# A change to a kernel

A Trainium2 kernel in raw Bass. Each change is traced through the code before it is run; then its result is given, and at the end why.

## The inputs

From the reference program:

~~~python
D_MODEL = 2048
BATCH = 1
SEQ = 128
DEPTH = 1
DEC_BATCH = 1
DEC_SEQ = 512
PAST_LEN = 256
GRID_W = 64
N_HEADS = 16
N_KV_HEADS = 4
HEAD_DIM = 128
Q_GROUP = N_HEADS // N_KV_HEADS
ATTN_WIDTH = N_HEADS * HEAD_DIM
KV_WIDTH = N_KV_HEADS * HEAD_DIM
WINDOW = 128
BLOCK = 128
CONV_WIDTH = D_MODEL // 2
CONV_KERNEL = 31
N_EXPERTS = 16
D_EXPERT = D_MODEL // 2
EC_FACTOR = 2
ROPE_BASE = 10000.0
EPS = 1e-6
N_MOD = 6
NEG = -1e30
SPLITS = (2 * CONV_WIDTH,
          2 * CONV_WIDTH + ATTN_WIDTH,
          2 * CONV_WIDTH + ATTN_WIDTH + KV_WIDTH,
          2 * CONV_WIDTH + ATTN_WIDTH + 2 * KV_WIDTH,
          2 * CONV_WIDTH + ATTN_WIDTH + 2 * KV_WIDTH + D_MODEL)
IN_COLS = 2 * CONV_WIDTH + ATTN_WIDTH + 2 * KV_WIDTH + 2 * D_MODEL
kernel_name = "hybrid_diffusion_conformer_swa_ec_step"
_drawn_inputs = setup_inputs
def setup_inputs(seed: int = 0) -> dict:
    key = jax.random.key(seed)
    ks = jax.random.split(key, 32)
    f32 = jnp.float32
    nrm = lambda k, shp, s: jax.random.normal(k, shp, f32) * s
    D = D_MODEL
    return {
        "x_prompt": nrm(ks[0], (BATCH, SEQ, D), 1.0),
        "x_sample": nrm(ks[1], (DEC_BATCH, DEC_SEQ, D), 1.0),
        "c": nrm(ks[2], (DEC_BATCH, D), 1.0),
        "cache_k": nrm(ks[3], (DEC_BATCH, DEPTH, PAST_LEN, N_KV_HEADS, HEAD_DIM), 1.0),
        "cache_v": nrm(ks[4], (DEC_BATCH, DEPTH, PAST_LEN, N_KV_HEADS, HEAD_DIM), 1.0),
        "c_ctx": nrm(ks[5], (D,), 1.0),
        "w_ada": nrm(ks[6], (DEPTH, D, N_MOD * D), 0.5 * D ** -0.5),
        "b_ada": nrm(ks[7], (DEPTH, N_MOD * D), 0.01),
        "norm1_g": 1.0 + nrm(ks[8], (DEPTH, D), 0.01),
        "w_in": nrm(ks[9], (DEPTH, D, IN_COLS), D ** -0.5),
        "conv_dw": nrm(ks[10], (DEPTH, CONV_KERNEL, CONV_WIDTH), CONV_KERNEL ** -0.5),
        "conv_dw_b": nrm(ks[11], (DEPTH, CONV_WIDTH), 0.01),
        "conv_ln_g": 1.0 + nrm(ks[12], (DEPTH, CONV_WIDTH), 0.01),
        "conv_ln_b": nrm(ks[13], (DEPTH, CONV_WIDTH), 0.01),
        "w_conv_out": nrm(ks[14], (DEPTH, CONV_WIDTH, D), CONV_WIDTH ** -0.5),
        "attn_sink": nrm(ks[15], (DEPTH, N_HEADS), 0.5),
        "w_attn_out": nrm(ks[16], (DEPTH, ATTN_WIDTH, D), ATTN_WIDTH ** -0.5),
        "w_out": nrm(ks[17], (DEPTH, D, D), D ** -0.5),
        "norm2_g": 1.0 + nrm(ks[18], (DEPTH, D), 0.01),
        "w_router": nrm(ks[19], (DEPTH, D, N_EXPERTS), D ** -0.5),
        "b_router": nrm(ks[20], (DEPTH, N_EXPERTS), 0.01),
        "w_exp_gate": nrm(ks[21], (DEPTH, N_EXPERTS, D, D_EXPERT), D ** -0.5),
        "w_exp_up": nrm(ks[22], (DEPTH, N_EXPERTS, D, D_EXPERT), D ** -0.5),
        "w_exp_down": nrm(ks[23], (DEPTH, N_EXPERTS, D_EXPERT, D), D_EXPERT ** -0.5),
        "final_norm_g": 1.0 + nrm(ks[24], (D,), 0.01),
    }
def setup_inputs(seed=0):
    import zlib
    import numpy as np
    out = dict(_drawn_inputs(seed))
    spreads = {}
    factors = {'cache_k': 6.151,
     'cache_v': 5.115,
     'b_ada': 4.327,
     'norm1_g': 5.971,
     'conv_dw_b': 8.0,
     'conv_ln_g': 8.0,
     'conv_ln_b': 8.0,
     'attn_sink': 8.0,
     'norm2_g': 8.0,
     'b_router': 8.0,
     'final_norm_g': 5.661}
    for name, (base, spread) in spreads.items():
        noise = np.random.default_rng([zlib.crc32(name.encode()), seed]).standard_normal(out[name].shape)
        drawn = base * np.exp(spread * noise) if base else spread * noise
        out[name] = __import__('jax').numpy.asarray(drawn.astype(out[name].dtype))
    for name, factor in factors.items():
        out[name] = (out[name] * factor).astype(out[name].dtype)
    return out
~~~

## The kernel

This version passes the check below. Parts that the changes do not touch are left out, as marked.

~~~python
import concourse.bass as bass
from concourse import mybir
from concourse.alu_op_type import AluOpType as ALU
F32 = mybir.dt.float32
F32R = mybir.dt.float32r
ACT = mybir.ActivationFunctionType
AX = mybir.AxisListType.X
ds = bass.ds
D = 2048
KT = D // 128
NL = 512
NC = 128
N = NL + NC
PAST = 256
NH, NKV, HD = 16, 4, 128
GROUP = NH // NKV
CW = D // 2
CT = CW // 128
TAPS = 31
PAD = TAPS // 2
NE = 16
FT = (D // 2) // 128
CAPL, CAPC = 2 * NL // NE, 2 * NC // NE
CAP = CAPL + CAPC
EPS = 1e-6
SCALE = HD ** -0.5
NEG = -1e30
HALF = N // 2
ZW = PAD + NL + 2 * PAD + NC + PAD
CO = ZW - 2 * PAD
UNIT = 2048
RAW, SPL = 4, 2
A1, QN, GN, SN, TN, CN, ON = 2 * KT, 24, 16, 32, 16, 8, 16
ADA = 6 * KT
U = 4
US = 8
G_Q = A1
G_G = G_Q + QN
G_S = G_G + GN
G_T = G_S + 3 * SN
G_C = G_T + TN
G_O = G_C + CN
G_E = G_O + ON
CREDIT = SPL
SLOTS = 2 * CAP
LAT0 = (0, SLOTS - CAPL)
CTX0 = (CAPL, CAP)
AHEAD = 3
PHASES = (KT, KT, FT, FT)
PIECES = sum(PHASES)
BODIES = NE // 4
BODY_PIECES, BODY_SCATTERS, BODY_INNERS = 4 * PIECES, 4 * 2 * KT, 4 * 2
OLD_ITEMS = 7
BODY_TURNS = 2 * (4 + KT // 2 + 4)
class Step:
    def __init__(self):
        self.pair = self.piece = self.scatter = self.turn = self.turned = self.slots_done = self.inner = self.outer = 0
        self.what = None
    def now(self, *what):
        self.what = what
        return self
def raw_use(first, stride, body, i, k):
    at = first + stride * k
    return at % RAW, at // RAW + i * (body * stride // RAW)
def build(nc, a, out):
    def sem(name):
        return nc.alloc_semaphore(name)
    base = 16512
    X0 = base
# ... lines 70 to 74 left out
    def at(name, shape, dtype, offset):
        offset = (offset + 31) // 32 * 32
        names[name] = nc.alloc_sbuf_tensor_at(name, shape, dtype, offset=offset)
        size = 4
        for x in shape[1:]:
            size *= x
        assert offset + size <= Z0, (name, offset + size)
        return names[name], offset + size
    hhi, o = at("hhi", [128, KT, N], F32R, X0)
    hlo, o = at("hlo", [128, KT, N], F32R, o)
    raw, o = at("raw", [128, RAW, UNIT], F32, R0)
# ... lines 86 to 88 left out
    SMALL = o
    mod, o = at("mod", [128, ADA, 2], F32, o)
    bada, o = at("bada", [128, ADA], F32, o)
    cond, o = at("cond", [128, KT, 2], F32, o)
# ... lines 93 to 99 left out
    ident, o = at("ident", [128, 128], F32, o)
    ones, o = at("ones", [128, 128], F32, o)
    mx, o = at("mx", [128, 2], F32, o)
    nm, o = at("nm", [128, 1], F32, o)
    dn, o = at("dn", [128, 3], F32, o)
    rd, o = at("rd", [128, 2], F32, o)
    brt, o = at("brt", [16, 1], F32, o)
    gates, o = at("gates", [128, 4], F32, o)
    xin, o = at("xin", [128, KT, N], F32, Y0)
    t1, o = at("t1", [128, N], F32, o)
    t2, o = at("t2", [128, N], F32, o)
    t3, o = at("t3", [128, N], F32, o)
    t4, o = at("t4", [128, N], F32, o)
    rstd, o = at("rstd", [128, N], F32, o)
    assert o <= SMALL
    zt, o = at("zt", [128, CT, ZW], F32, Y0)
    ctmp, o = at("ctmp", [128, CO], F32, o)
    ktg, o = at("ktg", [128, N + PAST], F32, o)
    vg, o = at("vg", [128, (N + PAST) // 128, HD], F32, o)
    qh, o = at("qh", [128, 2, N], F32, o)
    sm, o = at("sm", [128, 384], F32, o)
    pe_, o = at("pexp", [128, 640], F32, o)
    pn, o = at("pn", [128, 640], F32, o)
    pt_sb, o = at("pt_sb", [128, 640], F32, o)
    ao, o = at("ao", [128, 2, 128], F32, o)
    th, o = at("th", [128, 2, N], F32, o)
    mask, o = at("mask", [128, 384], F32, o)
    assert o <= SMALL, (o, SMALL)
    cost, o = at("cost", [128, N], F32, Y0)
    sint, o = at("sint", [128, N], F32, o)
    ra, o = at("ra", [128, N], F32, o)
    rb, o = at("rb", [128, N], F32, o)
    rbs, o = at("rbs", [128, N], F32, o)
    ro, o = at("ro", [128, N], F32, o)
# ... lines 134 to 138 left out
    ahi, o = at("ahi", [128, CT, N], F32R, Y0 + CT * ZW * 4)
    gl, o = at("gl", [128, 2, N], F32, o)
    att4, _ = at("att4", [128, 4, N], F32, o - 2 * N * 4)
    mo, o = at("mo", [128, 2, N], F32, o)
    lt1, o = at("lt1", [128, N], F32, o)
    lt2, o = at("lt2", [128, N], F32, o)
    assert o <= SMALL, (o, SMALL)
    ls1, _ = at("ls1", [128, 672], F32, Y0 + CT * ZW * 4)
    ls2, _ = at("ls2", [128, 672], F32, Y0 + CT * ZW * 4 + 2688)
    ls3, _ = at("ls3", [128, 672], F32, Y0 + CT * ZW * 4 + 2 * 2688)
    lq, _ = at("lq", [128, 2, 672], F32, Y0 + CT * ZW * 4 + 3 * 2688)
    xr, o = at("xr", [128, KT, N], F32, Y0)
    YE = o
    sq, o = at("sq", [128, N], F32, YE)
    ssum, o = at("ssum", [128, N], F32, o)
    e1, o = at("e1", [128, N], F32, o)
    e2, o = at("e2", [128, N], F32, o)
    e3, o = at("e3", [128, N], F32, o)
    h2t, o = at("h2t", [128, 1, N], F32, o)
    assert o <= SMALL, (o, SMALL)
    h2, o = at("h2", [128, 5, D], F32, X0)
    xhi, o = at("xhi", [128, 2, KT, SLOTS], F32R, o)
    xlo, o = at("xlo", [128, 2, KT, SLOTS], F32R, o)
    assert o <= R0
    ehi, o = at("ehi", [128, AHEAD, 1024], F32R, S0)
    elo, o = at("elo", [128, AHEAD, 1024], F32R, o)
    hthi, o = at("hthi", [128, FT, 128], F32R, o)
    zeros, _ = at("zeros", [128, 1024], F32, o)
# ... lines 167 to 172 left out
    PW = o
    wr, _ = at("wr", [128, KT, NE], F32, S0)
# ... lines 175 to 188 left out
    pu = nc.alloc_psum_tensor("pu", [128, 4, 512], F32)
    ps = nc.alloc_psum_tensor("ps", [128, 2, 512], F32)
    pt = nc.alloc_psum_tensor("pt", [128, 2, 512], F32)
    def dr(name, shape):
        return nc.dram_tensor(name, shape, F32).ap()
# ... lines 194 to 197 left out
    mx_d = dr("mixed_a", [KT, 128, N])
    raw_loaded = [sem(f"raw_loaded{i}") for i in range(RAW)]
    raw_freed = [sem(f"raw_freed{i}") for i in range(RAW)]
    hi_ready, lo_ready = sem("hi_ready"), sem("lo_ready")
    dense_mm = sem("dense_mm")
    psum_free = [sem("psum_free0"), sem("psum_free1")]
    ada_read = sem("ada_read")
    small_loaded = sem("small_loaded")
    x_loaded = [sem(f"x_loaded{i}") for i in range(4)]
    const_made = sem("const_made")
    cond_ready = sem("cond_ready")
    sq_made, sq_summed = sem("sq_made"), sem("sq_summed")
    norm_mm, norm_t, norm_sq = sem("norm_mm"), sem("norm_t"), sem("norm_sqrt")
    vec_done = sem("vec_done")
# ... lines 212 to 251 left out
    SEGS = [(0, 0, 0, HALF), (HALF, 1, 0, NL - HALF), (NL, 1, NL - HALF, HALF)]
    def att_steps():
        return [(h, j) for h in range(GROUP) for j in range(NL // 128 + 1)]
    STEPS = att_steps()
    NS = len(STEPS)
    CUT = [NS * k // US for k in range(US + 1)]
# ... lines 258 to 261 left out
        at_ = Step()
# ... lines 263 to 298 left out
    def keys_of(j):
        lo, hi = max(0, j - 1), min(NL // 128, j + 2)
        return lo, hi
    def sync_program(sp):
        def load(src, slot, use, first=False):
            if not first:
                sp.wait_ge(raw_freed[slot], 2 * use)
            sp.dma_start(raw[:, slot, :], src).then_inc(raw_loaded[slot], 16)
        for k in range(RAW):
            load(a["w_ada"][k], k, 0, first=True)
# ... lines 309 to 329 left out
    def pool_program(pool):
        def settle():
            pool.sem_inc(pool_passed, 1)
        pool.memset(ident[:, :], 0.0).then_inc(const_made, 1)
        pool.memset(ones[:, :], 1.0 / D).then_inc(const_made, 1)
        pool.wait_ge(const_made, 2)
        pool.affine_select(out=ident[:, :], in_=ident[:, :], compare_op=ALU.not_equal, fill=1.0, base=0,
                           pattern=[[-1, 128]], channel_multiplier=1).then_inc(const_made, 1)
        for dst, name in ((cond, "cond"), (bada, "b_ada"), (norms, "norms"), (taps, "taps"), (convp, "convp"),
                          (sinks, "sinks")):
            pool.dma_start(dst[:], a[name]).then_inc(small_loaded, 16)
        pool.dma_start(brt[:, :], a["b_router"]).then_inc(small_loaded, 16)
        for c in range(4):
            pool.dma_start(xin[:, 4 * c:4 * c + 4, :], a["x"][:, 4 * c:4 * c + 4, :]).then_inc(x_loaded[c], 16)
# ... lines 344 to 347 left out
        def store_v(n):
            pool.wait_ge(v_read, n + 1)
            pool.dma_start(out["v"][n], vst[:, NL:N]).then_inc(vx_stored, 16)
            pool.wait_ge(v_tok, n + 1)
            pool.dma_start(v_d[n], vtk[:, :].rearrange("p (t d) -> p t d", d=HD)).then_inc(v_stored, 16)
        def rotate(n, dst, state=None):
            pool.wait_ge(rope_b, n + 1)
            settle()
            for q in range(4):
                s = q ^ 1
                pool.dma_start(rbs[32 * q:32 * q + 32, :], rb[32 * s:32 * s + 32, :]).then_inc(rope_swapped, 16)
            pool.wait_ge(rope_out, n + 1)
            settle()
            pool.dma_start(dst, ro[:, :]).then_inc(rope_stored, 16)
            if state is not None:
                pool.dma_start(state, ro[:, NL:N]).then_inc(rope_stored, 16)
# ... lines 364 to 369 left out
        def load_group(i):
            pool.wait_ge(rope_stored, 16 * (2 * NKV + NH))
            pool.wait_ge(v_stored, 16 * NKV)
            pool.wait_ge(att_pv, NS * i)
            settle()
            pool.dma_start(ktg[:, 0:N], kT_d[i]).then_inc(kv_loaded, 16)
            pool.dma_start(ktg[:, N:N + PAST], a["cache_k"][i]).then_inc(kv_loaded, 16)
            pool.dma_start(vg[:, 0:5, :], v_d[i]).then_inc(kv_loaded, 16)
            pool.dma_start(vg[:, 5:7, :], a["cache_v"][i]).then_inc(kv_loaded, 16)
        def load_q(i, h):
            pool.wait_ge(att_qk, NS * i + 5 * h + 5)
            settle()
            pool.dma_start(qh[:, h % 2, :], qT_d[i * GROUP + h]).then_inc(q_loaded[h % 2], 16)
# ... lines 383 to 401 left out
        def gate_load(m, which):
            pool.dma_start(gl[:, m % 2, :], th_d[which * KT + m]).then_inc(gl_loaded[m % 2], 16)
# ... lines 404 to 430 left out
        with pool.Fori(0, KT) as m:
            pool.wait_ge(fin_y, m + 1)
            settle()
            pool.dma_start(out["y"][m], xr[:, ds(m, 1), :].rearrange("p a n -> p (a n)")).then_inc(fin_stored, 16)
        pool.wait_ge(fin_stored, 16 * KT)
        pool.wait_ge(vx_stored, 16 * NKV)
        pool.wait_ge(rope_stored, 16 * (2 * NKV + NH))
    def norm_chain(vec, act_side, step, total, mean, t, r, w1, w2, width):
        n = total
        def did(ins):
            nonlocal n
            ins.then_inc(step, 1)
            n += 1
            vec.wait_ge(step, n)
# ... lines 445 to 447 left out
        did(nc.vector.tensor_tensor(w2, r, r, ALU.mult))
        did(nc.vector.tensor_tensor(w2, w2, t, ALU.mult))
        did(nc.vector.tensor_scalar(w2, w2, -0.5, 1.5, ALU.mult, ALU.add))
        did(nc.vector.tensor_tensor(r, r, w2, ALU.mult))
        return n
    def tensor_program(pe):
        def ada_unit(slot, use, read, bank):
            pe.wait_ge(raw_loaded[slot], 16 * (use + 1))
            pe.wait_ge(ada_read, read)
            for kt in range(KT):
                last = nc.tensor.matmul(bank[:, 0:2], raw[:, slot, kt * 128:kt * 128 + 128], cond[:, kt, :],
                                        start=kt == 0, stop=kt == KT - 1)
            last.then_inc(raw_freed[slot], 2)
        def dense(d, p, dk, pk, hi, lo, k0, k1, off, kts):
            for kt in range(k0, k1):
                w = off + kt * 128
                for c in range(2):
                    o = pu[:, 2 * pk + c, 0:HALF]
                    cols = slice(c * HALF, c * HALF + HALF)
                    nc.tensor.matmul(o, whi[:, dk, w:w + 128], hi[:, kt, cols], start=kt == 0, stop=False)
                    nc.tensor.matmul(o, whi[:, dk, w:w + 128], lo[:, kt, cols], start=False, stop=False)
                    last = nc.tensor.matmul(o, wlo[:, dk, w:w + 128], hi[:, kt, cols], start=False,
                                            stop=kt == kts - 1)
            if k1 == kts:
                last.then_inc(dense_mm, 1)
        def dense_start(d, p, i=0, body=0):
            pe.wait_ge(hi_ready, d + 1)
            pe.wait_ge(lo_ready, d + 1)
            pe.wait_ge(psum_free[p % 2], i * (body // 2) + (p // 2 + 1))
        def mean_over_channels(src, dst, width, signal):
            for c in range(2):
                last = nc.tensor.matmul(dst[:, c, 0:width], ones[:, :], src[:, c * width:(c + 1) * width],
                                        start=True, stop=True)
            last.then_inc(signal, 1)
        pe.sem_inc(dense_mm, CREDIT)
        pe.sem_inc(att_qk, 10)
        pe.wait_ge(const_made, 3)
        pe.wait_ge(cond_ready, 1)
        with pe.Fori(0, A1 // RAW) as i:
            for k in range(RAW):
                ada_unit(*raw_use(0, 1, RAW, i, k), i * RAW + k + 1, pu[:, k, :])
        pe.wait_ge(sq_summed, KT)
        pe.wait_ge(ada_read, RAW + A1)
        mean_over_channels(t1, pu, HALF, norm_mm)
        pe.wait_ge(h_hi, KT)
        pe.wait_ge(h_lo, KT)
        for d in range(2 * NKV):
            dense_start(d, d)
            dense(d, d, d % 2, d % 2, hhi, hlo, 0, KT, 0, KT)
            if 1 <= d <= NKV:
# ... lines 498 to 527 left out
        def turn(i, n):
            h, j = STEPS[n]
            lo, hi = keys_of(j)
            blocks = hi - lo + 2 if j < 4 else 1
            pe.wait_ge(att_pn, i * NS + (n + 1))
            pe.wait_ge(att_out, i * NS + n)
            for b in range(blocks):
                last = nc.tensor.transpose(pt[:, 0, 128 * b:128 * b + 128] if b < 4 else ps[:, 1, 0:128],
                                           pn[:, 128 * b:128 * b + 128], ident[:, :])
            last.then_inc(att_tr, 1)
        def pv(i, n):
            h, j = STEPS[n]
            lo, hi = keys_of(j)
            vs = [*range(lo, hi), 5, 6] if j < 4 else [4]
            pe.wait_ge(att_pt, i * NS + (n + 1))
            for b, v in enumerate(vs):
                last = nc.tensor.matmul(pt[:, 0, 0:128], vg[:, v, :], pt_sb[:, 128 * b:128 * b + 128],
                                        start=b == 0, stop=b == len(vs) - 1)
            last.then_inc(att_pv, 1)
        with pe.Fori(0, SN // US) as i:
            for k in range(US):
# ... lines 549 to 552 left out
                for x, n in enumerate(steps):
                    qk(i, n)
                    dense(d, d, k % 2, k % 2, hhi, hlo, cuts[x], cuts[x + 1], 0, KT)
                    turn(i, n)
                    if x < 2:
                        at_ = G_S + 3 * k + 1 + x
                        ada_unit(at_ % RAW, at_ // RAW + i * (3 * US // RAW),
                                 i * (2 * US) + (RAW + A1 + 2 * k + x), pt[:, 1, :])
                    pv(i, n)
        D_T = QN + GN + SN
        for t in range(TN):
            d = D_T + t
            dense_start(d, d)
            for kt in range(KT):
                if t == 0:
                    pe.wait_ge(attn_hi, kt + 1)
# ... lines 569 to 594 left out
        for kt in range(KT):
# ... lines 596 to 625 left out
        last.then_inc(rt_pe, 1)
        def gather(g, ready, bank, u):
            pe.wait_ge(sel_made, ready)
            pe.wait_ge(psu_lo, u + 1)
            for kt in (2 * g, 2 * g + 1):
                o = ps[:, bank, SLOTS * (kt % 2):SLOTS * (kt % 2) + SLOTS]
                for t in range(5):
                    last = nc.tensor.matmul(o, h2[:, t, kt * 128:kt * 128 + 128], oh[:, t, :], start=t == 0,
                                            stop=t == 4)
            last.then_inc(psu_mm, 1)
        def scatter(m, c, x, y_count, s):
            if k_first(m, c):
                pe.wait_ge(y_lo, y_count)
            pe.wait_ge(sc_add, s + 1)
            cols = slice(128 * (m % 8), 128 * (m % 8) + 128)
            toks = slice(HALF * c, HALF * c + HALF)
            nc.tensor.matmul(pt[:, c, 0:HALF], yhi[:, cols], oht[:, x, toks], start=True, stop=False)
            nc.tensor.matmul(pt[:, c, 0:HALF], ylo[:, cols], oht[:, x, toks], start=False,
                             stop=True).then_inc(sc_mm, 1)
        def k_first(m, c):
            return m % 8 == 0 and c == 0
# ... lines 647 to 697 left out
    RV_LOGITS = 5
    RV_AFF = 5
    RV_MASK = RV_AFF + 2 + 2 * (CAPL // 8) + 2 * (CAPC // 8) + 1
    RV_MK5 = RV_MASK + 1
    RV_END = RV_MK5 + 1
# ... lines 703 to 707 left out
    def scalar_program(act):
        def split_hi(slot, use, d, dk):
            act.wait_ge(raw_loaded[slot], 16 * (use + 1))
            act.wait_ge(dense_mm, d_done(d))
            nc.scalar.copy(whi[:, dk, :], raw[:, slot, :]).then_inc(hi_ready, 1)
            act.wait_ge(hi_ready, d + 1)
            act.sem_inc(raw_freed[slot], 1)
        def ada_read_out(slot, use, n, bank):
            act.wait_ge(raw_freed[slot], 2 * use + 2)
            act.wait_ge(small_loaded, 16 * 7)
            nc.scalar.activation(mod[:, ds(n, 1), :].rearrange("p a c -> p (a c)"), bank[:, 0:2], ACT.Identity,
                                 bias=bada[:, ds(n, 1)]).then_inc(ada_read, 1)
        act.sem_inc(ada_read, RAW)
        act.wait_ge(small_loaded, 16 * 7)
        nc.scalar.activation(cond[:, :, :], cond[:, :, :], ACT.Silu).then_inc(cond_ready, 1)
        for kt in range(KT):
            act.wait_ge(x_loaded[kt // 4], 16)
            if kt >= 2:
                act.wait_ge(sq_summed, kt - 1)
            nc.scalar.activation((t2 if kt % 2 else t3)[:, :], xin[:, kt, :], ACT.Square).then_inc(sq_made, 1)
        with act.Fori(0, A1 // RAW) as i:
            for k in range(RAW):
                ada_read_out(*raw_use(0, 1, RAW, i, k), i * RAW + k, pu[:, k, :])
        act.wait_ge(norm_t, 2)
        nc.scalar.activation(rstd[:, :], t2[:, :], ACT.Sqrt).then_inc(norm_sq, 1)
        act.wait_ge(gsc_ready, 1)
        for kt in range(KT):
            act.wait_ge(xn_ready, kt + 1)
            nc.scalar.activation(hhi[:, kt, 0:NL], xin[:, kt, 0:NL], ACT.Identity, scale=gsc[:, kt, 0:1],
                                 bias=mod[:, kt, 0:1])
            nc.scalar.activation(hhi[:, kt, NL:N], xin[:, kt, NL:N], ACT.Identity, scale=gsc[:, kt, 1:2],
                                 bias=mod[:, kt, 1:2]).then_inc(h_hi, 1)
        def ahead(i, k, body, first, stride, d0, count, nxt):
            if isinstance(i, int) and i * body + k + 2 >= count:
                if nxt is None:
                    return None
                m = i * body + k + 2 - count
                return (*raw_use(nxt, 1, U, 0, m), d0 + count + m)
            return (*raw_use(first, stride, body, i, k + 2), i * body + (d0 + k + 2))
# ... lines 747 to 750 left out
        for d in range(2 * NKV):
            if d < NKV:
# ... lines 753 to 756 left out
                nc.scalar.copy(vst[:, :].rearrange("p (c n) -> p c n", c=2),
                               pu[:, 2 * (d % 2):2 * (d % 2) + 2, 0:HALF]).then_inc(v_read, 1)
                act.wait_ge(v_read, d + 1)
                act.sem_inc(psum_free[d % 2], 1)
            if 1 <= d <= NKV:
                n = d - 1
                act.wait_ge(v_tr, n + 1)
                if n:
                    act.wait_ge(v_stored, 16 * n)
                nc.scalar.copy(vtk[:, 0:640], pt[:, :, :].rearrange("p b n -> p (b n)")[:, 0:640]).then_inc(v_tok, 1)
            split_hi(*raw_use(G_Q, 1, U, 0, d + 2), d + 2, d % 2)
        with act.Fori(2 * NKV // U, QN // U) as i:
# ... lines 769 to 771 left out
        def glu(i, k):
            n = i * U + k
            if k % 2 == 0:
                act.wait_ge(dense_mm, n + (QN + 1 + CREDIT))
                act.wait_ge(glu_z, i * (U // 2) + k // 2)
                nc.scalar.activation(gsig[:, :].rearrange("p (c n) -> p c n", c=2),
                                     pu[:, 2 * (k % 2):2 * (k % 2) + 2, 0:HALF], ACT.Sigmoid).then_inc(glu_sig, 1)
                act.wait_ge(glu_sig, i * (U // 2) + k // 2 + 1)
                act.sem_inc(psum_free[0], 1)
# ... lines 781 to 791 left out
        def softmax(i, n):
# ... lines 793 to 803 left out
            else:
                nc.scalar.activation(pe_[:, 0:NC], ps[:, 0, 0:NC], ACT.Exp, bias=nm[:, 0:1], scale=SCALE,
                                     accum_out=dn[:, 0:1])
                nc.scalar.activation(dn[:, 1:2], sinks[:, head], ACT.Exp, bias=nm[:, 0:1]).then_inc(att_exp, 1)
        def turned(i, n):
            h, j = STEPS[n]
            lo, hi = keys_of(j)
            w = 128 * (hi - lo + 2) if j < 4 else 128
            act.wait_ge(att_tr, i * NS + (n + 1))
            last = nc.scalar.copy(pt_sb[:, 0:min(w, 512)], pt[:, 0, 0:min(w, 512)])
            if w > 512:
                last = nc.scalar.copy(pt_sb[:, 512:w], ps[:, 1, 0:w - 512])
            last.then_inc(att_pt, 1)
        def head_out(i, n):
            act.wait_ge(att_pv, i * NS + (n + 1))
            if n >= 2:
                act.wait_ge(att_stored[n % 2], (i * (NS // 2) + n // 2) * 16)
            else:
                act.wait_ge(att_stored[n % 2], (i * (NS // 2)) * 16)
            nc.scalar.copy(ao[:, n % 2, :], pt[:, 0, 0:128]).then_inc(att_out, 1)
        def stage_s(i):
            for k in range(US):
                steps = list(range(CUT[k], CUT[k + 1]))
                for x, n in enumerate(steps):
                    softmax(i, n)
                    turned(i, n)
                    if x < 2:
                        at_ = G_S + 3 * k + 1 + x
                        ada_read_out(at_ % RAW, at_ // RAW + i * (3 * US // RAW), i * (2 * US) + (A1 + 2 * k + x),
                                     pt[:, 1, :])
                    head_out(i, n)
                act.wait_ge(dense_mm, i * US + (QN + GN + k + 1 + CREDIT))
                act.wait_ge(th_stored[k % 2], (i * (US // 2) + k // 2) * 16)
                nc.scalar.activation(th[:, k % 2, :].rearrange("p (c n) -> p c n", c=2),
                                     pu[:, 2 * (k % 2):2 * (k % 2) + 2, 0:HALF], ACT.Tanh,
                                     scale=0.5).then_inc(th_ready, 1)
                act.wait_ge(th_ready, i * US + (k + 1))
                act.sem_inc(psum_free[k % 2], 1)
                slot, use, d2 = ahead(i, k, US, G_S, 3, QN + GN, SN, G_T)
                split_hi(slot, use, d2, k % 2)
        with act.Fori(0, SN // US - 1) as i:
            stage_s(i)
        stage_s(SN // US - 1)
        D_T = QN + GN + SN
        act.wait_ge(dense_mm, D_T + CREDIT)
        for m in range(KT):
            act.wait_ge(attn_loaded[m % 4], 16 * (m // 4 + 1))
            nc.scalar.copy(hhi[:, m, :], att4[:, m % 4, :]).then_inc(attn_hi, 1)
        def ln_squares():
            for m in range(CT):
                act.wait_ge(ln_c, 1 + m + 1)
                if m >= 2:
                    act.wait_ge(ln_sum2, m - 1)
                nc.scalar.activation(lq[:, m % 2, 0:CO], zt[:, m, 0:CO], ACT.Square).then_inc(ln_sq, 1)
        def ln_root():
            act.wait_ge(ln_c, LN_R)
            nc.scalar.activation(ls2[:, 0:CO], ls3[:, 0:CO], ACT.Sqrt).then_inc(norm_sq, 1)
        def ln_swish():
            act.wait_ge(ln_c, LN_RSTD)
            for m in range(CT):
# ... lines 864 to 872 left out
                if m == 0:
                    act.wait_ge(ln_c, LN_RSTD + CT)
                nc.scalar.copy(ahi[:, m, :], row[:, 0:N]).then_inc(ln_hi, 1)
        def finish_split(t, base_d, first, n_next, n):
            if t + 2 < n:
                split_hi(*raw_use(first, 1, U, 0, t + 2), base_d + t + 2, t % 2)
            elif n_next is not None:
                split_hi(*raw_use(n_next, 1, U, 0, t + 2 - n), base_d + t + 2, t % 2)
# ... lines 881 to 889 left out
        for m in range(KT):
            act.wait_ge(mix_sum, m + 1)
            nc.scalar.copy(hhi[:, m, :], (lt2 if m % 2 else lt1)[:, 0:N]).then_inc(mix_hi, 1)
            if m % 2:
                c = m // 2
# ... lines 895 to 903 left out
        for kt in range(KT):
# ... lines 905 to 910 left out
            nc.scalar.activation(h2t[:, 0, NL:N], row[:, NL:N], ACT.Identity, scale=gsc[:, kt, 1:2],
                                 bias=mod[:, 3 * KT + kt, 1:2]).then_inc(h2_act, 1)
            if kt >= 1:
                turned_hi(kt - 1)
        turned_hi(KT - 1)
        act.wait_ge(h2_tr, KT)
        nc.scalar.activation(lgT[:, :], ps[0:16, :, :].rearrange("p b n -> p (b n)")[:, 0:N], ACT.Identity,
                             bias=brt[:, 0:1]).then_inc(rt_act, 1)
        act.wait_ge(rt_vec, 2)
        nc.scalar.activation(sm5[:, :, :], sm5[:, :, :], ACT.Exp).then_inc(rt_act, 1)
        act.wait_ge(rt_vec, RV_END)
        def piece_hi(i, slot):
            unit, use = raw_use(G_E, 1, BODY_PIECES // 2, i, slot // 2)
            act.wait_ge(raw_loaded[unit], 16 * (use + 1))
            cols = slice(1024 * (slot % 2), 1024 * (slot % 2) + 1024)
            nc.scalar.copy(ehi[:, slot % 3, :], raw[:, unit, cols]).then_inc(ex_hi, 1)
        def gather_hi(g, buf, bank, u):
            act.wait_ge(psu_mm, u + 1)
            v = ps[:, bank, 0:2 * SLOTS].rearrange("p (k s) -> p k s", k=2)
            nc.scalar.copy(xhi[:, buf, 2 * g:2 * g + 2, :], v).then_inc(psu_hi, 1)
        def outer_hi(x, h, pieces, scattered, turned):
            act.wait_ge(ex_mm, pieces)
            act.wait_ge(sc_mm, scattered)
            act.wait_ge(psu_lo, turned + 2)
            nc.scalar.activation(yhi[:, :].rearrange("p (c n) -> p c n", c=2), pu[:, 2 * h:2 * h + 2, :],
                                 ACT.Identity, scale=gates[:, x:x + 1]).then_inc(y_hi, 1)
        for n in range(AHEAD):
            piece_hi(0, n)
        for g in range(KT // 2):
            gather_hi(g, 0, g % 2, g)
        def experts(i, last_body):
            for st in body_steps():
# ... lines 943 to 947 left out
                elif kind == "slots":
                    act.wait_ge(psu_mm, i * BODY_TURNS + (KT // 2 + st.turn + 1))
                    if h == 0:
                        nc.scalar.copy(oht[:, x, 0:256], ps[:, st.turn % 2, 0:256]).then_inc(psu_hi, 1)
                    else:
                        nc.scalar.copy(oht[:, x, NL:N], ps[:, st.turn % 2, 0:NC]).then_inc(psu_hi, 1)
                elif kind == "gather":
                    gather_hi(k, (st.pair + 1) % 2, st.turn % 2, i * BODY_TURNS + (KT // 2 + st.turn))
# ... lines 956 to 959 left out
                elif kind == "inner":
                    act.wait_ge(ex_mm, i * BODY_PIECES + st.piece)
                    nc.scalar.activation(hid[:, :], pu[:, 2 * h, :], ACT.Silu).then_inc(hid_silu, 1)
                elif kind == "outer":
                    outer_hi(x, h, i * BODY_PIECES + st.piece, i * BODY_SCATTERS + st.scatter,
# ... lines 965 to 969 left out
        for kt in range(KT):
# ... lines 971 to 976 left out
    def d_done(d):
        D_C = QN + GN + SN + TN
        if isinstance(d, int):
            prev = d - SPL
            if prev < D_C:
                return prev + 1 + CREDIT
            if prev < D_C + CN:
                return D_C + 2 * (prev - D_C + 1) + CREDIT
            return prev + CN + 1 + CREDIT
        return d + (1 + CREDIT - SPL)
    LN_R = 1 + CT + 2
    LN_RSTD = LN_R + 4
    ln_sum2 = sem("ln_sum2")
    def turned_hi(kt):
        nc.scalar.wait_ge(h2_tr, kt + 1)
        nc.scalar.copy(h2[:, :, kt * 128:kt * 128 + 128],
                       pu[:, 2 * (kt % 2):2 * (kt % 2) + 2, :].rearrange("p b n -> p (b n)")[:, 0:640]
                       .rearrange("p (t c) -> p t c", c=128)).then_inc(h2_hi, 1)
    def vector_program(vec):
        chain = [0]
        def link(ins):
            chain[0] += 1
            ins.then_inc(vec_done, 1)
            vec.wait_ge(vec_done, chain[0])
        def split_lo(slot, use, d, dk):
            vec.wait_ge(hi_ready, d + 1)
            nc.vector.tensor_tensor(wlo[:, dk, :], raw[:, slot, :], whi[:, dk, :].bitcast(F32),
                                    ALU.subtract).then_inc(lo_ready, 1)
            vec.wait_ge(lo_ready, d + 1)
            vec.sem_inc(raw_freed[slot], 1)
# ... lines 1007 to 1010 left out
        for kt in range(KT):
# ... lines 1012 to 1020 left out
        nc.vector.reciprocal(t2[:, :], t4[:, :]).then_inc(norm_t, 1)
        vec.wait_ge(norm_sq, 1)
        link(nc.vector.tensor_tensor(t3[:, :], rstd[:, :], rstd[:, :], ALU.mult))
        link(nc.vector.tensor_tensor(t3[:, :], t3[:, :], t4[:, :], ALU.mult))
        link(nc.vector.tensor_scalar(t3[:, :], t3[:, :], -0.5, 1.5, ALU.mult, ALU.add))
        link(nc.vector.tensor_tensor(rstd[:, :], rstd[:, :], t3[:, :], ALU.mult))
        vec.wait_ge(ada_read, RAW + A1)
        vec.wait_ge(small_loaded, 16 * 7)
        nc.vector.tensor_scalar(negsink[:, :], sinks[:, :], -1.0, None, ALU.mult)
        nc.vector.scalar_tensor_tensor(out=gsc[:, :, :], in0=mod[:, KT:2 * KT, :], scalar=1.0,
                                       in1=norms[:, 0, :, :], op0=ALU.add, op1=ALU.mult).then_inc(gsc_ready, 1)
        for kt in range(KT):
            nc.vector.tensor_tensor(xin[:, kt, :], xin[:, kt, :], rstd[:, :], ALU.mult).then_inc(xn_ready, 1)
        vec.wait_ge(gsc_ready, 1)
        for kt in range(KT):
# ... lines 1036 to 1121 left out
        def normalise(i, n):
            h, j = STEPS[n]
            lo, hi = keys_of(j)
            w = 128 * (hi - lo) + PAST if j < 4 else NC
            v = i * (4 * NS) + 4 * n
            vec.wait_ge(att_exp, i * NS + (n + 1))
            nc.vector.reduce_sum(rd[:, 0:1], dn[:, 0:3 if j < 4 else 2], AX).then_inc(att_v, 1)
            vec.wait_ge(att_v, v + 3)
            nc.vector.reciprocal(rd[:, 1:2], rd[:, 0:1]).then_inc(att_v, 1)
            vec.wait_ge(att_v, v + 4)
            vec.wait_ge(att_tr, i * NS + n)
            nc.vector.tensor_scalar(pn[:, 0:w], pe_[:, 0:w], rd[:, 1:2], None, ALU.mult).then_inc(att_pn, 1)
# ... lines 1134 to 1153 left out
        def stage_s(i):
            for k in range(US):
                steps = list(range(CUT[k], CUT[k + 1]))
                for x, n in enumerate(steps):
                    maxima(i, n)
                    normalise(i, n)
                    conv(i, k, x, len(steps))
                vec.wait_ge(dense_mm, i * US + (QN + GN + k + 1 + CREDIT))
                slot, use, d2 = ahead(i, k, US, G_S, 3, QN + GN, SN, G_T)
                split_lo(slot, use, d2, k % 2)
        with vec.Fori(0, SN // US - 1) as i:
            stage_s(i)
        stage_s(SN // US - 1)
        D_T = QN + GN + SN
        vec.wait_ge(ada_read, RAW + ADA)
        nc.vector.tensor_scalar(ghalf[:, :, :], mod[:, 2 * KT:3 * KT, :], 0.5, None, ALU.mult)
        link(nc.vector.scalar_tensor_tensor(out=gsc[:, :, :], in0=mod[:, 4 * KT:5 * KT, :], scalar=1.0,
                                            in1=norms[:, 1, :, :], op0=ALU.add, op1=ALU.mult))
        for m in range(KT):
            vec.wait_ge(attn_hi, m + 1)
            nc.vector.tensor_tensor(hlo[:, m, :], att4[:, m % 4, :], hhi[:, m, :].bitcast(F32),
                                    ALU.subtract).then_inc(attn_lo, 1)
        def finish_split(t, base_d, first, n_next, n):
            if t + 2 < n:
                split_lo(*raw_use(first, 1, U, 0, t + 2), base_d + t + 2, t % 2)
            elif n_next is not None:
                split_lo(*raw_use(n_next, 1, U, 0, t + 2 - n), base_d + t + 2, t % 2)
        lnc = [0]
        def ln(ins):
            lnc[0] += 1
            ins.then_inc(ln_c, 1)
        def ln_link(ins):
            ln(ins)
            vec.wait_ge(ln_c, lnc[0])
        def ln_mean():
            vec.wait_ge(conv_done, TAPS * CT)
            nc.vector.tensor_reduce(ls1[:, 0:CO], zt[:, :, 0:CO].rearrange("p m c -> p c m"), AX,
                                    ALU.add).then_inc(ln_sum, 1)
        def ln_centre():
# ... lines 1193 to 1197 left out
            for m in range(CT):
                vec.wait_ge(ln_sq, m + 1)
                row = lq[:, m % 2, 0:CO]
                if m == 0:
                    nc.vector.tensor_copy(ls1[:, 0:CO], row).then_inc(ln_sum2, 1)
                else:
                    vec.wait_ge(ln_sum2, m)
                    nc.vector.tensor_tensor(ls1[:, 0:CO], ls1[:, 0:CO], row, ALU.add).then_inc(
                        ln_sum2 if m < CT - 1 else ln_sum, 1)
        def ln_rstd():
# ... lines 1208 to 1220 left out
        def ln_low():
            for m in range(CT):
                vec.wait_ge(ln_hi, m + 1)
                row = lt2 if m % 2 else lt1
                nc.vector.tensor_tensor(alo[:, m, :], row[:, 0:N], ahi[:, m, :].bitcast(F32),
                                        ALU.subtract).then_inc(ln_lo, 1)
# ... lines 1227 to 1247 left out
        for m in range(KT):
            p = D_T + TN + m
            vec.wait_ge(dense_mm, p + 1 + CREDIT)
            use = KT // 2 + m // 2 + 1
            vec.wait_ge(gl_loaded[m % 2], 16 * use)
            vec.wait_ge(ml_loaded[m % 2], 16 * (m // 2 + 1))
            row = (lt2 if m % 2 else lt1)[:, 0:N]
# ... lines 1255 to 1259 left out
            vec.sem_inc(psum_free[m % 2], 1)
            nc.vector.tensor_tensor(row, row, mo[:, m % 2, :], ALU.add).then_inc(mix_sum, 1)
            vec.wait_ge(mix_hi, m + 1)
            nc.vector.tensor_tensor(hlo[:, m, :], row, hhi[:, m, :].bitcast(F32), ALU.subtract).then_inc(mix_lo, 1)
            if m % 2:
                finish_split(m // 2, D_T + TN, G_C, G_O, CN)
# ... lines 1266 to 1285 left out
        def ntl(ins):
            nt[0] += 1
            ins.then_inc(norm_t, 1)
            vec.wait_ge(norm_t, nt[0])
# ... lines 1290 to 1301 left out
        for kt in range(KT):
# ... lines 1303 to 1306 left out
        def rt(ins):
            rv[0] += 1
            ins.then_inc(rt_vec, 1)
            vec.wait_ge(rt_vec, rv[0])
# ... lines 1311 to 1345 left out
        nc.vector.memset(gates[:, :], 0.0).then_inc(zeroed, 1)
        nc.vector.memset(pu[:, 2:4, :], 0.0).then_inc(zeroed, 1)
        vec.wait_ge(zeroed, 7)
        vec.sem_inc(psu_lo, 2)
        vec.sem_inc(sc_add, 2)
        vec.sem_inc(y_lo, 1)
        def select(pair):
            b4 = [128, 4, CAPL]
            for x in range(2):
                e = pair * 2 + x
                at_ = ds(e, 1) if not isinstance(e, int) else slice(e, e + 1)
                lat, ctx = LAT0[x], CTX0[x]
                nc.vector.tensor_tensor(oh[:, 0:4, lat:lat + CAPL], posm[:, 0:4, at_].to_broadcast(b4),
                                        iota[:, 0:CAPL].unsqueeze(1).to_broadcast(b4), ALU.is_equal)
                last = nc.vector.tensor_tensor(oh[:, 4, ctx:ctx + CAPC], posm[:, 4, at_].to_broadcast([128, CAPC]),
                                               iota[:, 0:CAPC], ALU.is_equal)
            last.then_inc(sel_made, 1)
        def piece_lo(n, slot):
            vec.wait_ge(ex_hi, n + 1)
            cols = slice(1024 * (slot % 2), 1024 * (slot % 2) + 1024)
            unit = (G_E + slot // 2) % RAW
            nc.vector.tensor_tensor(elo[:, slot % 3, :], raw[:, unit, cols], ehi[:, slot % 3, :].bitcast(F32),
                                    ALU.subtract).then_inc(ex_lo, 1)
            if slot % 2:
                vec.wait_ge(ex_lo, n + 1)
                vec.sem_inc(raw_freed[unit], 2)
        def gather_lo(g, buf, bank, u):
            vec.wait_ge(psu_hi, u + 1)
            v = ps[:, bank, 0:2 * SLOTS].rearrange("p (k s) -> p k s", k=2)
            nc.vector.tensor_tensor(xlo[:, buf, 2 * g:2 * g + 2, :], v, xhi[:, buf, 2 * g:2 * g + 2, :].bitcast(F32),
                                    ALU.subtract).then_inc(psu_lo, 1)
        def scatter_add(m, c, s):
            vec.wait_ge(sc_mm, s + 1)
            for t0, cc, c0, c1 in SEGS:
                if cc == c:
                    w = 1 if t0 >= NL else 0
                    last = nc.vector.scalar_tensor_tensor(out=xr[:, m, t0:t0 + c1 - c0], in0=pt[:, c, c0:c1],
                                                          scalar=mod[:, 5 * KT + m, w:w + 1],
                                                          in1=xr[:, m, t0:t0 + c1 - c0], op0=ALU.mult, op1=ALU.add)
            last.then_inc(sc_add, 1)
        def outer_lo(x, h, n):
            vec.wait_ge(y_hi, n + 1)
            nc.vector.scalar_tensor_tensor(out=ylo[:, :].rearrange(c2, c=2), in0=pu[:, 2 * h:2 * h + 2, :],
                                           scalar=gates[:, x:x + 1],
                                           in1=yhi[:, :].bitcast(F32).rearrange(c2, c=2), op0=ALU.mult,
                                           op1=ALU.subtract).then_inc(y_lo, 1)
# ... lines 1392 to 1396 left out
        def experts(i, last_body):
            for st in body_steps():
# ... lines 1399 to 1422 left out
                elif kind == "inner":
                    vec.wait_ge(hid_silu, i * BODY_INNERS + (st.inner + 1))
                    nc.vector.tensor_tensor(hid[:, :], hid[:, :], pu[:, 2 * h + 1, :], ALU.mult).then_inc(hid_done, 1)
                elif kind == "outer":
                    outer_lo(x, h, i * BODY_INNERS + st.outer)
# ... lines 1428 to 1434 left out
        for kt in range(KT):
# ... lines 1436 to 1443 left out
        def fin(ins):
            fc[0] += 1
            ins.then_inc(fin_c, 1)
            vec.wait_ge(fin_c, fc[0])
# ... lines 1448 to 1454 left out
        for kt in range(KT):
# ... lines 1456 to 1459 left out
        def _(sp):
            sync_program(sp)
        @block.gpsimd
        def _(pool):
            pool_program(pool)
        @block.tensor
        def _(pe):
            tensor_program(pe)
        @block.scalar
        def _(act):
            scalar_program(act)
        @block.vector
        def _(vec):
            vector_program(vec)
def laid_out(x):
    import numpy as np
    def f(v):
        return np.ascontiguousarray(v)
    def blocks(w, m=1):
        k, n = w.shape
        v = w.reshape(k // 128, 128, n // 128 // m, m, 128).transpose(2, 1, 3, 0, 4)
        return f(v).reshape(n // 128 // m, 128, -1)
    def per_channel(v):
        return f(np.asarray(v).reshape(-1, 128).T)
# ... lines 1484 to 1510 left out
    def columns(w, m):
        k, n = w.shape
        return w.reshape(k // 128, 128, n // m, m).transpose(2, 0, 1, 3)
# ... lines 1514 to 1516 left out
        both = np.concatenate([g, u], axis=3).reshape(2 * KT, 128, 1024)
# ... lines 1518 to 1543 left out
def kernel(**inputs):
# ... lines 1545 to 1550 left out
    for name, v in host.items():
        arrays[f"in_{name}"] = v
        args[name] = nc.dram_tensor(f"in_{name}", v.shape, F32, kind="ExternalInput").ap()
    outs = {"y": (KT, 128, N), "k": (NKV, 128, NC), "v": (NKV, 128, NC)}
    oaps = {n: nc.dram_tensor(f"out_{n}", s, F32, kind="ExternalOutput").ap() for n, s in outs.items()}
# ... lines 1556 to 1563 left out
~~~

## The check

Each version is built for the chip and then run in the instruction-level simulator with its race detector on. The run must end, and the outputs must be finite and agree with the reference within bounds. A version can fail by a data race, a semaphore race, a deadlock, NaN or inf, wrong values, a read of memory that it has not written, or a refusal by the build. The simulator fills memory that was never written with NaN and refuses most reads of bytes that still belong to an earlier tile.

## Change 1, to the kernel above

~~~diff
--- before.py
+++ after.py
@@ -105,13 +105,15 @@
     rd, o = at("rd", [128, 2], F32, o)
     brt, o = at("brt", [16, 1], F32, o)
     gates, o = at("gates", [128, 4], F32, o)
+    row4, _ = at("row4", [128, RAW, 128], F32, X0)
+    row1, _ = at("row1", [128, 128], F32, SMALL - 512)
     xin, o = at("xin", [128, KT, N], F32, Y0)
     t1, o = at("t1", [128, N], F32, o)
     t2, o = at("t2", [128, N], F32, o)
     t3, o = at("t3", [128, N], F32, o)
     t4, o = at("t4", [128, N], F32, o)
     rstd, o = at("rstd", [128, N], F32, o)
-    assert o <= SMALL
+    assert o <= SMALL - 512
     zt, o = at("zt", [128, CT, ZW], F32, Y0)
     ctmp, o = at("ctmp", [128, CO], F32, o)
     ktg, o = at("ktg", [128, N + PAST], F32, o)
@@ -124,7 +126,7 @@
     ao, o = at("ao", [128, 2, 128], F32, o)
     th, o = at("th", [128, 2, N], F32, o)
     mask, o = at("mask", [128, 384], F32, o)
-    assert o <= SMALL, (o, SMALL)
+    assert o <= SMALL - 512, (o, SMALL)
     cost, o = at("cost", [128, N], F32, Y0)
     sint, o = at("sint", [128, N], F32, o)
     ra, o = at("ra", [128, N], F32, o)
@@ -142,7 +144,7 @@
     mo, o = at("mo", [128, 2, N], F32, o)
     lt1, o = at("lt1", [128, N], F32, o)
     lt2, o = at("lt2", [128, N], F32, o)
-    assert o <= SMALL, (o, SMALL)
+    assert o <= SMALL - 512, (o, SMALL)
     ls1, _ = at("ls1", [128, 672], F32, Y0 + CT * ZW * 4)
     ls2, _ = at("ls2", [128, 672], F32, Y0 + CT * ZW * 4 + 2688)
     ls3, _ = at("ls3", [128, 672], F32, Y0 + CT * ZW * 4 + 2 * 2688)
@@ -155,7 +157,7 @@
     e2, o = at("e2", [128, N], F32, o)
     e3, o = at("e3", [128, N], F32, o)
     h2t, o = at("h2t", [128, 1, N], F32, o)
-    assert o <= SMALL, (o, SMALL)
+    assert o <= SMALL - 512, (o, SMALL)
     h2, o = at("h2", [128, 5, D], F32, X0)
     xhi, o = at("xhi", [128, 2, KT, SLOTS], F32R, o)
     xlo, o = at("xlo", [128, 2, KT, SLOTS], F32R, o)
@@ -202,6 +204,7 @@
     dense_mm = sem("dense_mm")
     psum_free = [sem("psum_free0"), sem("psum_free1")]
     ada_read = sem("ada_read")
+    ada_turned, mod_ready = sem("ada_turned"), sem("mod_ready")
     small_loaded = sem("small_loaded")
     x_loaded = [sem(f"x_loaded{i}") for i in range(4)]
     const_made = sem("const_made")
@@ -451,11 +454,13 @@
         did(nc.vector.tensor_tensor(r, r, w2, ALU.mult))
         return n
     def tensor_program(pe):
-        def ada_unit(slot, use, read, bank):
+        def ada_unit(slot, use, read, bank, row):
             pe.wait_ge(raw_loaded[slot], 16 * (use + 1))
             pe.wait_ge(ada_read, read)
+            if row is not None:
+                nc.tensor.transpose(bank[:, 128:130], row, ident[0:2, 0:2])
             for kt in range(KT):
-                last = nc.tensor.matmul(bank[:, 0:2], raw[:, slot, kt * 128:kt * 128 + 128], cond[:, kt, :],
+                last = nc.tensor.matmul(bank[0:2, 0:128], cond[:, kt, :], raw[:, slot, kt * 128:kt * 128 + 128],
                                         start=kt == 0, stop=kt == KT - 1)
             last.then_inc(raw_freed[slot], 2)
         def dense(d, p, dk, pk, hi, lo, k0, k1, off, kts):
@@ -483,11 +488,17 @@
         pe.sem_inc(att_qk, 10)
         pe.wait_ge(const_made, 3)
         pe.wait_ge(cond_ready, 1)
-        with pe.Fori(0, A1 // RAW) as i:
+        for k in range(RAW):
+            ada_unit(*raw_use(0, 1, RAW, 0, k), k + 1, pu[:, k, :], None)
+        with pe.Fori(1, A1 // RAW) as i:
             for k in range(RAW):
-                ada_unit(*raw_use(0, 1, RAW, i, k), i * RAW + k + 1, pu[:, k, :])
+                ada_unit(*raw_use(0, 1, RAW, i, k), i * RAW + k + 1, pu[:, k, :], row4[0:2, k, :])
         pe.wait_ge(sq_summed, KT)
         pe.wait_ge(ada_read, RAW + A1)
+        for k in range(RAW):
+            last = nc.tensor.transpose(pu[:, k, 128:130], row4[0:2, k, :], ident[0:2, 0:2])
+        last.then_inc(ada_turned, 1)
+        pe.wait_ge(mod_ready, 1)
         mean_over_channels(t1, pu, HALF, norm_mm)
         pe.wait_ge(h_hi, KT)
         pe.wait_ge(h_lo, KT)
@@ -557,8 +568,10 @@
                     if x < 2:
                         at_ = G_S + 3 * k + 1 + x
                         ada_unit(at_ % RAW, at_ // RAW + i * (3 * US // RAW),
-                                 i * (2 * US) + (RAW + A1 + 2 * k + x), pt[:, 1, :])
+                                 i * (2 * US) + (RAW + A1 + 2 * k + x), pt[:, 1, :], row1[0:2, :])
                     pv(i, n)
+        pe.wait_ge(ada_read, RAW + ADA)
+        nc.tensor.transpose(pt[:, 1, 128:130], row1[0:2, :], ident[0:2, 0:2]).then_inc(ada_turned, 1)
         D_T = QN + GN + SN
         for t in range(TN):
             d = D_T + t
@@ -712,11 +725,16 @@
             nc.scalar.copy(whi[:, dk, :], raw[:, slot, :]).then_inc(hi_ready, 1)
             act.wait_ge(hi_ready, d + 1)
             act.sem_inc(raw_freed[slot], 1)
-        def ada_read_out(slot, use, n, bank):
+        def add_bias(n, bank):
+            at_ = slice(n, n + 1) if isinstance(n, int) else ds(n, 1)
+            return nc.scalar.activation(mod[:, at_, :].rearrange("p a c -> p (a c)"), bank[:, 128:130], ACT.Identity,
+                                        bias=bada[:, at_])
+        def ada_read_out(slot, use, n, bank, row):
             act.wait_ge(raw_freed[slot], 2 * use + 2)
-            act.wait_ge(small_loaded, 16 * 7)
-            nc.scalar.activation(mod[:, ds(n, 1), :].rearrange("p a c -> p (a c)"), bank[:, 0:2], ACT.Identity,
-                                 bias=bada[:, ds(n, 1)]).then_inc(ada_read, 1)
+            last = nc.scalar.copy(row, bank[0:2, 0:128])
+            if n is not None:
+                last = add_bias(n, bank)
+            last.then_inc(ada_read, 1)
         act.sem_inc(ada_read, RAW)
         act.wait_ge(small_loaded, 16 * 7)
         nc.scalar.activation(cond[:, :, :], cond[:, :, :], ACT.Silu).then_inc(cond_ready, 1)
@@ -725,9 +743,16 @@
             if kt >= 2:
                 act.wait_ge(sq_summed, kt - 1)
             nc.scalar.activation((t2 if kt % 2 else t3)[:, :], xin[:, kt, :], ACT.Square).then_inc(sq_made, 1)
-        with act.Fori(0, A1 // RAW) as i:
+        for k in range(RAW):
+            ada_read_out(*raw_use(0, 1, RAW, 0, k), None, pu[:, k, :], row4[0:2, k, :])
+        with act.Fori(1, A1 // RAW) as i:
             for k in range(RAW):
-                ada_read_out(*raw_use(0, 1, RAW, i, k), i * RAW + k, pu[:, k, :])
+                ada_read_out(*raw_use(0, 1, RAW, i, k), i * RAW + (k - RAW), pu[:, k, :], row4[0:2, k, :])
+        nc.scalar.copy(row1[0:2, :], pu[0:2, RAW - 1, 0:128])
+        act.wait_ge(ada_turned, 1)
+        for k in range(RAW):
+            last = add_bias(A1 - RAW + k, pu[:, k, :])
+        last.then_inc(mod_ready, 1)
         act.wait_ge(norm_t, 2)
         nc.scalar.activation(rstd[:, :], t2[:, :], ACT.Sqrt).then_inc(norm_sq, 1)
         act.wait_ge(gsc_ready, 1)
@@ -829,8 +854,8 @@
                     turned(i, n)
                     if x < 2:
                         at_ = G_S + 3 * k + 1 + x
-                        ada_read_out(at_ % RAW, at_ // RAW + i * (3 * US // RAW), i * (2 * US) + (A1 + 2 * k + x),
-                                     pt[:, 1, :])
+                        ada_read_out(at_ % RAW, at_ // RAW + i * (3 * US // RAW), i * (2 * US) + (A1 + 2 * k + x - 1),
+                                     pt[:, 1, :], row1[0:2, :])
                     head_out(i, n)
                 act.wait_ge(dense_mm, i * US + (QN + GN + k + 1 + CREDIT))
                 act.wait_ge(th_stored[k % 2], (i * (US // 2) + k // 2) * 16)
@@ -844,6 +869,8 @@
         with act.Fori(0, SN // US - 1) as i:
             stage_s(i)
         stage_s(SN // US - 1)
+        act.wait_ge(ada_turned, 2)
+        add_bias(ADA - 1, pt[:, 1, :]).then_inc(mod_ready, 1)
         D_T = QN + GN + SN
         act.wait_ge(dense_mm, D_T + CREDIT)
         for m in range(KT):
@@ -1024,7 +1051,7 @@
         link(nc.vector.tensor_tensor(t3[:, :], t3[:, :], t4[:, :], ALU.mult))
         link(nc.vector.tensor_scalar(t3[:, :], t3[:, :], -0.5, 1.5, ALU.mult, ALU.add))
         link(nc.vector.tensor_tensor(rstd[:, :], rstd[:, :], t3[:, :], ALU.mult))
-        vec.wait_ge(ada_read, RAW + A1)
+        vec.wait_ge(mod_ready, 1)
         vec.wait_ge(small_loaded, 16 * 7)
         nc.vector.tensor_scalar(negsink[:, :], sinks[:, :], -1.0, None, ALU.mult)
         nc.vector.scalar_tensor_tensor(out=gsc[:, :, :], in0=mod[:, KT:2 * KT, :], scalar=1.0,
@@ -1165,7 +1192,7 @@
             stage_s(i)
         stage_s(SN // US - 1)
         D_T = QN + GN + SN
-        vec.wait_ge(ada_read, RAW + ADA)
+        vec.wait_ge(mod_ready, 2)
         nc.vector.tensor_scalar(ghalf[:, :, :], mod[:, 2 * KT:3 * KT, :], 0.5, None, ALU.mult)
         link(nc.vector.scalar_tensor_tensor(out=gsc[:, :, :], in0=mod[:, 4 * KT:5 * KT, :], scalar=1.0,
                                             in1=norms[:, 1, :, :], op0=ALU.add, op1=ALU.mult))
~~~

### Trace

1. The hunks, in order.
- Adds `row4` [128, 4, 128] at `X0` (over `hhi`) and `row1` [128, 128] at `SMALL - 512`.
- Four asserts tighten to `o <= SMALL - 512`.
- Adds semaphores `ada_turned` and `mod_ready`.
- `ada_unit`: swaps the operands, writes `bank[0:2, 0:128]`, and first transposes `row` into `bank[:, 128:130]`.
- PE prologue: trip 0 is peeled, four tail transposes follow, then `ada_turned` +1 and a wait `mod_ready >= 1`.
- PE stage S passes `row1`. A tail transpose into `pt[:, 1, 128:130]` adds `ada_turned` +1.
- ACT: adds `add_bias`. `ada_read_out` copies the row, then biases an earlier unit.
- ACT prologue: trip 0 is peeled, `row1` is seeded from `pu[0:2, 3, 0:128]`, and four tail biases end in `mod_ready` +1.
- ACT stage S: the `mod` index drops by 1. A tail bias writes `mod[95]`.
- DVE: two `ada_read` waits become `mod_ready >= 1` and `>= 2`.

2. Are the operands legal? With `cond[:, kt, :]` [128, 2] as lhsT and `raw` [128, 128] moving, the output is [2, 128], which matches `bank[0:2, 0:128]`. The transpose maps `row` [2, 128] with `ident[0:2, 0:2]` to [128, 2] at fp32 columns 128:130, byte 512, inside the bank. All start partitions are 0. The shapes agree.

3. Does the transpose spoil the accumulation in the same bank? It issues before the group. The `start=kt == 0` matmul clears written-bits, not data, and the group writes columns 0:128 only. Columns 128:130 keep their values for ACT.

4. Prologue counts. A1 = 32 and RAW = 4. `ada_read` starts at 4, and read-out u brings it to 4 + u + 1.
- Unit u waits `ada_read >= u + 1`, which needs read-out u − 4. That read-out wrote `row4[k]` and last read bank k.
- Trip 0: needs 1..4, met by the credit, with no transpose.
- Trip 1, k = 0: needs 5. It transposes unit 0's row, and ACT writes `mod[4 + 0 − 4] = mod[0]`.
- Trip 4, k = 2: unit 18 needs 19, and ACT writes `mod[14]`.
- Trip 7, k = 3: unit 31 needs 32, and ACT writes `mod[27]`.
- The increment sits on the second ACT instruction. ScalarE's queue is strict FIFO, so the copy issues ahead of it.
- ACT overwrites `row4[k]` only after `raw_freed[slot] >= 2 * use + 2`. The last matmul raises it, and matmuls complete in program order after the transpose, which is itself a matmul.
- The dropped `small_loaded` wait is covered by `act.wait_ge(small_loaded, 16 * 7)` ahead of the Silu.

5. The prologue tail on bank 3 of `pu`. ACT runs these in order:
- read-out 31, whose `add_bias(27, ...)` carries `.then_inc(ada_read, 1)` and brings `ada_read` to 36;
- `nc.scalar.copy(row1[0:2, :], pu[0:2, RAW - 1, 0:128])`, with no increment;
- `act.wait_ge(ada_turned, 1)`.

PE waits `sq_summed >= 16` and `ada_read >= RAW + A1` = 36. It then issues transposes into `pu[:, k, 128:130]` for k = 0..3.

What orders the `row1` copy against the k = 3 transpose? The value 36 comes from the instruction before the copy, so it says nothing about the copy. The `ada_turned` wait comes after the copy on ACT, so the copy does not wait for PE. `sq_summed` counts DVE sums of squares that ACT issued before the read-outs, so it carries no news of the copy either.

The ACT read covers bank 3, partitions 0:2, columns 0:128. The PE write covers bank 3, partitions 0:128, columns 128:130. The bytes are disjoint, but both touch bank 3 in quadrant 0. The Trainium skill, "PSUM — Partial Sum Buffer", states that two engines on one bank and quadrant at once raise a collision even on disjoint columns. It says to guard by bank, not by address. Both instructions are released by the same increment to 36, so they can overlap in time. The three earlier transposes are only two columns wide each. This is an unordered PSUM bank conflict.

6. After the tail. ACT biases `mod[28..31]` after `ada_turned >= 1`, and PE holds `mean_over_channels` into `pu` banks 0 and 1 until `mod_ready >= 1`. DVE's wait on `mod_ready` comes after `norm_sq`, which follows `norm_mm`, which follows `mod_ready`. ACT raises `mod_ready` before its `norm_t` wait, so no cycle forms.

7. `row4` over `hhi`. It takes 4 × 128 × 4 = 2048 bytes at `X0`. Its last read is the tail transpose. ACT writes `hhi` after its own `ada_turned >= 1` wait, so the write follows that read. Each `row4[0:2, k]` is written under its own name in trip 0 before trip 1 reads it.

8. Stage S with `row1`. SN // US = 4, and unit number u = 32 + 16i + 2k + x.
- PE waits `ada_read >= u + 4`, which needs read-out u − 1, the writer of `row1`.
- First unit, u = 32: needs 36 and reads `row1` holding unit 31. The seed copy issued after the increment to 36. It is covered through `mod_ready >= 1`, raised later on ACT's FIFO queue and waited on by PE. ACT rewrites `mod[31]` with the same value.
- Is that rewrite ordered with DVE's read of `mod[:, 16:32]`? ACT waited `gsc_ready >= 1` earlier, so yes. ACT's own prologue reads touch `mod[0..15]` only.
- Middle, i = 2, k = 3, x = 1: u = 71, wait 75, writes `mod[70]`.
- Last, u = 95: wait 99, writes `mod[94]`.
- Tail: PE waits 100 = RAW + ADA and transposes unit 95, ACT waits `ada_turned >= 2` and writes `mod[95]`, and DVE waits `mod_ready >= 2`.
- Each new semaphore has one producing engine and two increments in order, so each wait has one meaning.
- The next PE use of `pt[:, 1, :]` after the tail bias is partly in left-out lines. The printed `scatter` comes after waits that follow ACT's later work.

9. Space. The lines that set `Y0`, `SMALL` and `Z0` are left out, so the four tightened asserts cannot be summed. Lines 134 to 138 and 167 to 188 are also left out, so other tenants of the 512 bytes below `SMALL` cannot be listed. No finding rests on them.

10. Weighing. Values, indices and counts agree in steps 2 to 4 and 6 to 8. The one open fault is step 5. ACT's seed copy of `row1` reads `pu` bank 3 while PE's tail transpose writes the same bank and quadrant, and no semaphore links them on any schedule. It is met at the end of the prologue. A build refusal from the asserts in step 9 would come earlier but is not shown by the printed lines. The forecast is a data race, reported as a PSUM bank conflict. A pass would need the detector to judge by bytes alone.

Verdict before the run: it fails with a data race (chance of passing: 17 in 100).

### Result

The version failed with a data race.

~~~text
PsumBankConflict: PSUM bank conflict (core 0): PE WRITE(pu) and the earlier Activation READ(pu) both use PSUM bank 3, partitions 0-31, and nothing orders them: the earlier instruction is Activation instruction #78 and engine PE is only synchronized with Activation instructions through #77.
Prior Instruction I-10792 : ACT TensorCopy out=[dt.float32@row1_73_set:[[128, 2], [1, 128]]] in=[dt.float32@pu_set+1536:[[2048, 2], [1, 128]]] 
Current Instruction I-1568 :  PE Matmult out=[dt.float32@pu_set+1664:[[2048, 128], [1, 2]]] in=[dt.float32@ident_64_set:[[128, 2], [1, 2]], dt.float32@row4_72_set+384:[[512, 2], [1, 128]]] start_tensor_calc=True stop_tensor_calc=True is_transpose=True tile_size=(32, 128) tile_position=(0, 0)  update:S[ada_turned]++1
~~~

## Trying a fix

Step 5 found this fault: ACT #78, the copy into `row1`, against I-1568, the k = 3 transpose into bank 3; PE knows ACT only through #77, the read-out that completes 36. The copy must run after `ada_turned >= 1`, inside the span that `mod_ready` already closes.

~~~diff
--- before.py
+++ after.py
@@ -749,6 +749,6 @@
             for k in range(RAW):
                 ada_read_out(*raw_use(0, 1, RAW, i, k), i * RAW + (k - RAW), pu[:, k, :], row4[0:2, k, :])
+        act.wait_ge(ada_turned, 1)
         nc.scalar.copy(row1[0:2, :], pu[0:2, RAW - 1, 0:128])
-        act.wait_ge(ada_turned, 1)
         for k in range(RAW):
             last = add_bias(A1 - RAW + k, pu[:, k, :])
~~~

The copy now follows all four tail transposes, and PE stays off `pu` until `mod_ready >= 1`, which ACT raises after the copy. The transposes write columns 128:130 and clear written-bits, so the row in columns 0:128 survives. No count changes. The remaining risk is a later fault that the first one hid: stage S, the tail on `pt` bank 1, or an unprinted tenant under `row1`. The printed orders there hold, so a pass is likely. Chance of passing: 84 in 100.

The patched version passed the check.

The pass confirms that the swap orders the seed copy behind the tail transposes and leaves the row in columns 0:128 readable; the patched version was not run on a chip. The patch cures the fault without a new wait. The try's "must" is too strong: an increment on the copy itself, waited for by TensorE before the k = 3 transpose, would also order the pair. The printed code shows no second place to mend.

## Why change 1 failed

The rule comes from the Trainium skill, "PSUM — Partial Sum Buffer": two engines must not use one bank and quadrant without an order, whatever the columns. Before the change each read-out was a single ScalarE instruction that itself carried the `ada_read` increment, so TensorE's wait for 36 covered the last read of bank 3.

A chip run would go wrong when the two overlap: that page reports `PSUM_COLLISION`, status 1004, and colliding readers that mostly get wrong data, with less of it wrong for smaller footprints (chip not run).

The trace in hindsight. Step 5 decided it. One sentence there is false: "Both instructions are released by the same increment to 36". Only TensorE waits for 36. The copy had no wait of its own and followed `add_bias(27, ...)` in ScalarE's queue.

The counts in steps 4, 7 and 8 recompute as written. Step 5's account of `sq_summed` and step 6's link from `norm_mm` to `norm_sq` rested on left-out lines. Step 9 misstates what is left out: `SMALL = o` is printed, though its value rests on left-out lines, and two lines between 167 and 188 (`PW` and `wr`) are printed too. The run began, so the four asserts of step 9 hold. The doubts of steps 8 and 9, on `pt[:, 1, :]` and on tenants below `SMALL`, raised nothing in the simulator run of the patched version. That version also kept the transpose ahead of the matmuls in `ada_unit`, as step 3 allowed. The trace named no second fault.

To carry over. When a change adds an access to PSUM after the instruction that carries the increment another engine waits on, check that engine's next access to the same bank and quadrant, read or write, even on disjoint columns. That wait covers nothing issued after the incrementing instruction.
